# A change to a kernel

A Trainium2 kernel in raw Bass. Each change is traced through the code before it is run; then its result is given, and at the end why.

## The inputs

From the reference program:

~~~python
D_MODEL = 1024
BATCH = 1
SEQ = 256
DEPTH = 2
N_MIXERS = 3
NORM_EPS = 1e-6
ROPE_THETA = 500000.0
NEG_INF = -1e30
POS_OFFSET_MAX = 4096
DILATED_PAIRS = ((128, 1), (512, 4), (2048, 16))
A_GROUPS = len(DILATED_PAIRS)
A_HEAD_DIM = 128
A_HEADS = D_MODEL // A_HEAD_DIM
ROT_DIM = A_HEAD_DIM // 4
B_HEAD_DIM = 64
B_HEADS = D_MODEL // B_HEAD_DIM
B_DECAY_LORA = 64
B_ICLR_LORA = 64
B_GATE_LORA = 128
B_N_MU = 8
B_DECAY_SCALE = math.exp(-0.5)
B_GN_EPS = 64e-5
C_HEADS = D_MODEL // 64
C_Q_LORA = 384
C_KV_LORA = 128
C_NOPE = 64
C_ROPE = ROT_DIM
C_V = 64
Q_BLOCK = 128
D_FF = 2816
N_EXPERTS = 8
TOP_K = 2
D_FF_EXPERT = 3584
kernel_name = "hybrid_dilated_rwkv7_mla_moe_encoder"
~~~

The reference program's inputs, by name, type and shape:

~~~text
x: float32 [1, 256, 1024]
positions: int32 [1, 256]
ln_mix: float32 [2, 1024]
ln_ffn: float32 [2, 1024]
a_wqkv: float32 [1, 1024, 9216]
a_qk_norm: float32 [1, 2, 3, 128]
a_wo: float32 [1, 1024, 1024]
b_mu: float32 [1, 8, 1024]
b_wrkv: float32 [1, 3, 1024, 1024]
b_w0: float32 [1, 2, 1024]
b_w1: float32 [1, 2, 1024, 64]
b_w2: float32 [1, 2, 64, 1024]
b_a0: float32 [1, 2, 1024]
b_a1: float32 [1, 2, 1024, 64]
b_a2: float32 [1, 2, 64, 1024]
b_g1: float32 [1, 1024, 128]
b_g2: float32 [1, 128, 1024]
b_kk: float32 [1, 1024]
b_ka: float32 [1, 1024]
b_rk: float32 [1, 1024]
b_lnx: float32 [1, 2, 1024]
b_wo: float32 [1, 1024, 1024]
c_wa: float32 [0, 1024, 544]
c_qa_norm: float32 [0, 384]
c_kva_norm: float32 [0, 128]
c_wq_b: float32 [0, 384, 1536]
c_wkv_b: float32 [0, 128, 2048]
c_qk_norm: float32 [0, 2, 96]
c_wo: float32 [0, 1024, 1024]
f_w13: float32 [1, 1024, 5632]
f_w2: float32 [1, 2816, 1024]
m_router: float32 [1, 1024, 8]
m_w13: float32 [1, 8, 1024, 7168]
m_w2: float32 [1, 8, 3584, 1024]
~~~

## The kernel

This version passes the check below. Parts that the changes do not touch are left out, as marked.

~~~python
import collections
import math
from contextlib import ExitStack
import numpy as np
import concourse.bass as bass
from concourse import mybir
F32 = mybir.dt.float32
I32 = mybir.dt.int32
ALU = mybir.AluOpType
ACT = mybir.ActivationFunctionType
AX = mybir.AxisListType.X
P = 128
D = 1024
S = 256
T = S // P
# ... lines 16 to 24 left out
EXPERTS = 8
RH = 64
# ... lines 27 to 29 left out
COLS = (slice(0, RH), slice(RH, P))
# ... lines 31 to 54 left out
CAP = 96
OVER = 6
LIGHT = 64
RANK_AT = (0, 4, 1, 5, 2, 6, 3, 7)
IS_LIGHT = tuple(r >= 4 for r in RANK_AT)
ROOM = tuple(LIGHT if a else CAP for a in IS_LIGHT)
RUNS_AT = tuple((2 if a else 3) * (GE // 2) for a in IS_LIGHT)
RUNS0 = tuple(sum(RUNS_AT[:n]) for n in range(EXPERTS + 1))
RESULTS0 = tuple(2 + sum(1 if a and e < EXPERTS - 1 else 2 for e, a in enumerate(IS_LIGHT[:n])) for n in range(EXPERTS + 1))
# ... lines 64 to 69 left out
C_HALF = C_TIE + 64
C_ROW = C_HALF + 2
# ... lines 72 to 75 left out
C_ALL = C_FORCE + EXPERTS
U16, UOFF, L16, LOFF, UI, US, LI, LS = range(8)
def constants():
# ... lines 79 to 81 left out
    where = np.arange(S)
# ... lines 83 to 100 left out
    first, last = (i < P // 2)[:, None].astype(np.float32), (i >= P // 2)[:, None].astype(np.float32)
# ... lines 102 to 122 left out
def build(nc, x_in, xp_in, pos_in, const_in, mask_in, vec_in, rows_in, qk_rows, qk_cols, wqkv, awo, wrkv, w0, w1, w2, a0, a1, a2,
          g1, g2, bwo, fw13, fw2, router, mw13, mw2, out):
    ctx = ExitStack()
    with ctx:
        arena = ctx.enter_context(nc.sbuf_tensor("arena", [P, WORDS], F32))
        ps = ctx.enter_context(nc.psum_tensor("ps", [P, 8, 512], F32))
# ... lines 129 to 146 left out
        const = fixed.take(C_ALL)
# ... lines 148 to 193 left out
        place = m.take(T, EXPERTS + 1)
        place2 = m.take(T, 2 * EXPERTS)
# ... lines 196 to 207 left out
        pick = m.take(2, T, P)
        pickT = m.take(2, T, P)
# ... lines 210 to 213 left out
        yb = m.take(D)
# ... lines 215 to 247 left out
        def hid_block(j, t, i):
            n, h = 4 * j, down_blocks(j)
            rows, n = (hidF[0], n) if n < 16 else (hidF[1], n - 16)
# ... lines 251 to 351 left out
        pick_ok, pickT_ps, pickT_sb, picked_ps, picked_sb = (sem(n) for n in ("pick_ok", "pickT_ps", "pickT_sb", "picked_ps", "picked_sb"))
        up_ps, sge_sb, hide_sb, hidT_sb, down_ps, y_sb, back_ps, back_sb, last_half = (
            sem(n) for n in ("up_ps", "sge_sb", "hide_sb", "hidT_sb", "down_ps", "result_sb", "back_ps", "back_sb", "last_half"))
# ... lines 355 to 450 left out
        filled = [sum(32 if v < MOE0 else 16 for v in range(u + 1) if slot_in_turn[v] == r) for u, r in enumerate(slot_in_turn)]
        before_it = [max((v for v in range(u) if slot_in_turn[v] == r), default=None) for u, r in enumerate(slot_in_turn)]
# ... lines 453 to 462 left out
        def down_quarter(j, i, n):
            h = down_blocks(j)
            return unit(DN0 + j)[:, 0:2 * h * D].rearrange("p (k n) -> p k n", n=D)[:, h * i:h * i + h, 512 * n:512 * n + 512]
        for n, plan in enumerate(plans):
            for kind, g, u in plan:
                if kind == "down":
                    free[u] = (down_ps, n * (GE // 2) + g + 1)
                elif IS_LIGHT[n]:
                    free[u] = (up_ps, RUNS0[n] + g + 1)
                else:
# ... lines 473 to 478 stand in the diff
            return stat[:, 2 + t:3 + t]
        def qk_tile(n, t):
            return n // 9 * 12 + n % 9 // 3 * 4 + n % 3 * 2 + t
        def tile_half(n, t, half):
            if n % 3 < 2:
                return qn[:, n % 3, t].rearrange("p h d -> p (h d)")[:, 256 * half:256 * half + 256]
            return v[:, t, n % 9 // 3, 256 * half:256 * half + 256]
        def piece_home(eng, k):
            t, cols = k // 2, slice(k % 2 * 512, k % 2 * 512 + 512)
            eng.wait_ge(back_sb, RETURNED - 4 + k + 1)
            eng.dma_start(out[t * P:(t + 1) * P, cols], x[:, t, cols]).then_inc(out_done, 16)
        @block.sync
        def _(sp):
# ... lines 492 to 498 left out
            def ff_unit(kind, u, w13, wd, ff, rows=512):
# ... lines 500 to 502 left out
                else:
                    n = rows // P
                    s = unit(u)[:, 0:n * D].rearrange("p (k n) -> p k n", n=D)
                    halves(u, (s[:, 0:n // 2], s[:, n // 2:n]), (wd[:, 0:n // 2], wd[:, n // 2:n]))
            def wait_free(u):
                if u < U_QKV:
                    back = u - RQ_SLOTS
                elif u < U_QKV + R:
# ... lines 511 to 519 left out
            for u in range(U_QKV):
# ... lines 521 to 523 left out
                if u == 6:
                    sp.dma_start(const[:, C_TRI:C_ALL], const_in[:, C_TRI:C_ALL]).then_inc(in_mask, 16)
                    sp.dma_start(amask.rearrange("p t n -> p (t n)"), mask_in).then_inc(in_mask, 16)
                hg, g, kind = u // 9, u % 9 // 3, u % 3
                col = (kind * GROUPS + g) * D + hg * 512
# ... lines 529 to 547 left out
            def lora_params(q):
                c = q * RQ
                for j, (wj, w_bias) in enumerate(((w2[0], w0[0]), (w2[1], w0[1]), (a2[0], a0[0]), (a2[1], a0[1]))):
                    sp.dma_start(par_l[0:LORA, j], wj[:, c:c + RQ]).then_inc(in_par, 16)
                    sp.dma_start(par_l[LORA:LORA + 1, j], w_bias[c:c + RQ].unsqueeze(0)).then_inc(in_par, 16)
            sp.wait_ge(x_done, 4)
            for j, w in enumerate((w1[0], w1[1], a1[0], a1[1])):
# ... lines 555 to 560 left out
            def expert_unit(u, e):
                kind, g, _ = plans[(u - MOE0) // U_EXPERT][(u - MOE0) % U_EXPERT]
                tiled_unit(u, (mw13 if kind == "up" else mw2)[bass.ds(e, 1), g])
# ... lines 564 to 577 left out
            def diagonal_blocks(q):
# ... lines 579 to 581 left out
                for b in range(8):
                    c = slice(b * BLK, (b + 1) * BLK)
# ... lines 584 to 587 left out
                for half, dst in ((slice(0, RH), lin), (slice(RH, P), lin_x)):
# ... lines 589 to 598 left out
                for b in range(8):
                    c = slice(b * BLK, (b + 1) * BLK)
# ... lines 601 to 628 left out
            def first_free(u):
                slot = slot_of(u)
# ... lines 631 to 655 left out
            with sp.Fori(0, OVER) as j:
                with sp.If(j < many):
# ... lines 658 to 669 left out
                    for t in range(T):
                        sp.wait_ge(back_sb, j * 4 + (RETURNED + 2 * t + 2))
# ... lines 672 to 674 left out
        def _(pe):
            mm = pe.matmul
            def run(o, pairs, **kw):
                for n, (a, b) in enumerate(pairs):
                    last = mm(o, a, b, start=(n == 0), stop=(n == len(pairs) - 1))
                return last
# ... lines 681 to 813 left out
            for hg in range(HG):
# ... lines 815 to 916 left out
                def scores(j):
# ... lines 918 to 924 left out
                    run(ps[:, bank, S + P:512], [(qT[:, 2, h, q], kT[:, 2, h, q])]).then_inc(sc_ps, 1)
# ... lines 926 to 980 left out
            run(ps[:, 2, 0:S], [(lg1[:, k, :], MIXES[5][2][:, k, :]) for k in range(KB)]).then_inc(mix_ps, 1)
            def project(c):
# ... lines 983 to 987 left out
                run(ps[:, 6 + c % 2, :], [(MIXES[5 + j][2][:, k, t * P:(t + 1) * P], w[:, k, :]) for k in range(KB)]).then_inc(rkv_ps, 1)
# ... lines 989 to 1085 left out
            def chain_of(q, late):
                turn = [17 * late]
                def four(done, of, by, width=P, rows=slice(0, P), cols=slice(0, P)):
                    bank = 5 + turn[0] % 3
                    turn[0] += 1
                    if width == RH:
                        cols = slice(0, RH)
# ... lines 1093 to 1101 left out
            def head_turn(q):
# ... lines 1103 to 1219 left out
                for t in range(T):
                    last = run(ps[:, bank, t * RQ:(t + 1) * RQ], [(sgT[:, t * P:(t + 1) * P], par_g[q % 2])])
# ... lines 1222 to 1278 left out
            def out_part(n, ks):
                for t in range(T):
                    for k in ks:
                        mm(ps[:, 4 + 2 * n + t, :], moT[:, k, t * P:(t + 1) * P], w[n][:, k, :], start=(k == 0), stop=False)
# ... lines 1283 to 1295 left out
            def router_logits(t):
                for k in range(KB):
# ... lines 1298 to 1301 left out
                    last = mm(ps[:, 4 + 2 * t, 0:EXPERTS], hT[:, k, t * P:(t + 1) * P], rw[:, k, :], start=(k == 0), stop=(k == KB - 1))
                last.then_inc(lg_ps, 1)
            for t in range(T):
                for n in range(2):
                    if (t, n) == (1, 1):
                        x_transposes(0, (x_done, 6))
                    for k in (6, 7):
                        last = mm(ps[:, 4 + 2 * n + t, :], moT[:, k, t * P:(t + 1) * P], w[n][:, k, :], start=False, stop=(k == KB - 1))
# ... lines 1310 to 1315 left out
            run(ps[:, 5, 0:EXPERTS], [(tri(US), chosen[:, 0, :])])
            run(ps[:, 5, EXPERTS:2 * EXPERTS], [(tri(US), chosen[:, 1, :]), (ones, chosen[:, 0, :])]).then_inc(place_ps, 1)
            run(ps[:, 6, 0:EXPERTS], [(ones, chosen[:, 0, :]), (ones, chosen[:, 1, :])]).then_inc(place_ps, 1)
            def pick_transposes(c, b, chosen):
                pe.wait_ge(pick_ok, chosen * 2)
                for t in range(T):
                    last = pe.transpose(ps[:, 4, t * P:(t + 1) * P], pick[:, b, t, :], ident)
                last.then_inc(pickT_ps, 1)
            def gather_half(b, half, width, back=None):
                if half and back is not None:
                    pe.wait_ge(pickT_sb, back)
                for k in range(4):
                    f = (4 * half + k) * P
                    last = run(ps[:, (7, 4)[half], k * P:k * P + width], [(xn[:, t, f:f + P], pick[:, b, t, 0:width]) for t in range(T)])
                last.then_inc(picked_ps, 1)
            def scatter(results, b, back, width):
                pe.wait_ge(y_sb, results)
                pe.wait_ge(pickT_sb, back)
                for k in range(4):
                    t, h = k // 2, k % 2
                    run(ps[:, (4, 7, 0, 1)[k], :], [(pickT[0:width, b, t, :], yb[0:width, h * 512:(h + 1) * 512])]).then_inc(back_ps, 1)
            def expert(n, runs, results, light, c, b, plan, landed, between=None):
                per = 2 if light else 3
                def down_halves(g, w, first, end, rest=None):
                    for k in range(4):
                        if k == 2 and rest is not None:
                            rest()
                        for a, r in enumerate(COLS):
                            last = mm(ps[r, 5, :], hidT[:, g % 2, k, 0:64], w[:, k, a * 512:(a + 1) * 512],
                                      start=(first and k == 0), stop=(end and k == 3), skip_group_check=True)
                    return last
                def down_quarters(g, w, first, end):
                    for k in range(4):
                        for a, r in enumerate(QUADS):
                            last = mm(ps[r, 6, 0:256], hidT[:, g % 2, k, 64:CAP], w[:, k, a * 256:(a + 1) * 256],
# ... lines 1351 to 1353 left out
                for kind, g, u in plan:
                    by_half = n is EXPERTS - 1 and u == MOE_END - 1
                    if by_half:
                        pe.wait_ge(last_half, 16)
                    else:
                        landed(u)
                    if kind == "up":
                        w = unit(u).rearrange("p (k n) -> p k n", n=512)
# ... lines 1362 to 1367 stand in the diff
                            for a, r in enumerate(COLS):
                                last = mm(ps[r, g % 4, 0:256], picked[:, b, k, 0:64], w[:, k, a * 256:(a + 1) * 256], start=(k == 0), stop=(k == KB - 1))
                        last.then_inc(up_ps, 1)
                        pair.append(w)
                        if g % 2 and not light:
                            if p >= 2:
                                pe.wait_ge(hide_sb, runs + (3 * (p - 2) + 3))
                            if between is not None:
                                bank_back(n, p)
                            for k in range(KB):
                                for a, r in enumerate(QUADS):
                                    last = mm(ps[r, (7, 4)[p % 2], 0:256], picked[:, b, k, 64:CAP], pair[a % 2][:, k, a // 2 * 256:a // 2 * 256 + 256],
                                              start=(k == 0), stop=(k == KB - 1))
                            last.then_inc(up_ps, 1)
                        if g % 2:
                            pair = []
                            if between is not None:
                                between(p)
                    else:
                        w = unit(u).rearrange("p (k n) -> p k n", n=D)
                        first, end = g == 0, g == GE // 2 - 1
                        pe.wait_ge(hidT_sb, n * (GE // 2) + (g + 1))
                        if first:
                            pe.wait_ge(y_sb, results)
                        if light:
                            down_halves(g, w, first, end, (lambda: landed(u)) if by_half else None).then_inc(down_ps, 1)
                        elif end:
                            down_halves(g, w, first, end)
                            down_quarters(g, w, first, end).then_inc(down_ps, 1)
                        else:
                            down_quarters(g, w, first, end)
                            down_halves(g, w, first, end).then_inc(down_ps, 1)
            pe.wait_ge(rms_xn, 6)
# ... lines 1401 to 1408 stand in the diff
                elif p and n:
                    pe.wait_ge(back_sb, 4 * (n - 1) + (1, 2, 3, None, None, 4)[p - 1])
# ... lines 1411 to 1417 stand in the diff
                        pe.wait_ge(pickT_sb, n)
                    elif k == 2:
                        pe.wait_ge(back_sb, 4 * e + 1)
                    elif k == 3 and n + 1 < EXPERTS:
                        pe.wait_ge(picked_sb, 2 * (n + 1) + 1)
                    elif k == 3:
                        pe.wait_ge(back_sb, 4 * e + 2)
                    t, h = k // 2, k % 2
                    run(ps[:, (4, 7)[p % 2], :], [(pickT[0:ROOM[e], e % 2, t, :], yb[0:ROOM[e], h * 512:(h + 1) * 512])]).then_inc(back_ps, 1)
                elif p in (3, 4) and n + 1 < EXPERTS:
                    if p == 3:
                        pe.wait_ge(pick_ok, 2 * (n + 2))
                    if n:
                        pe.wait_ge(back_sb, 4 * (n - 1) + (p - 1))
                    gather_half((n + 1) % 2, p - 3, ROOM[n + 1])
                elif p == 6:
                    if n + 1 < EXPERTS:
                        pe.wait_ge(picked_sb, 2 * (n + 1) + 2)
                    else:
                        pe.wait_ge(back_sb, RETURNED - 5)
                    pick_transposes(n + 1, n % 2, n + 1)
            for n in range(EXPERTS):
                expert(n, RUNS0[n], RESULTS0[n], IS_LIGHT[n], n + 1, n % 2, plans[n], lambda u: arrived(pe, u), lambda p: side_work(n, p))
            pe.wait_ge(back_sb, RETURNED - 4)
# ... lines 1442 to 1450 stand in the diff
                with pe.If(j < many):
                    def landed(u):
                        pe.wait_ge(slot_full[slot_of(u)], j * (16 * over_uses[slot_of(u)]) + filled[u])
                    n = j + EXPERTS
                    pe.wait_ge(back_sb, j * 4 + RETURNED)
# ... lines 1456 to 1458 left out
                    expert(n, j * UPS + RUNS0[FULL], j * 2 + RESULTS0[FULL], False, n + 1, 0, over_plan, landed)
                    scatter(j * 2 + (RESULTS0[FULL] + 2), 0, j + (EXPERTS + 1), CAP)
        @block.scalar
        def _(act):
            act.dma_start(const[:, 0:C_TRI], const_in[:, 0:C_TRI]).then_inc(in_const, 16)
# ... lines 1464 to 1481 left out
            def heads_in(b):
                act.wait_ge(oT_ps, b + 1)
                for f in range(2):
                    last = act.activation(oT[:, 2 * b + f, :].rearrange("p (l q r) -> p r q l", q=4, r=4),
                                          ps[:, TURN_BANK[b], f * S:(f + 1) * S].rearrange("p (r q l) -> p r q l", r=4, q=4), ACT.Copy)
# ... lines 1487 to 1491 left out
            for hg in range(HG):
                def move(n, t):
                    kind, g = n % 3, n % 9 // 3
                    if kind < 2 and n >= hg * 9:
                        c = qk_tile(n, t)
                        act.wait_ge(qkT_ps, c + 1)
                        act.activation((qT, kT)[kind][:, g, :, t * P:(t + 1) * P],
                                       ps[:, 2 + c % 2, :].rearrange("p (h n) -> p h n", h=4), ACT.Copy,
# ... lines 1500 to 1511 left out
                def copy_first(n):
# ... lines 1513 to 1515 left out
                    act.activation(first_sum, ps[:, n % 2, 0:256], ACT.Copy, scale=x_scale(0)).then_inc(copied, 1)
                def copy_mid(n):
                    act.wait_ge(proj_ready, product(n, "S2"))
                    act.activation(mid_sum, ps[:, n % 2, 0:256], ACT.Copy, scale=x_scale(1)).then_inc(copied, 1)
                def copy_late(n):
                    act.wait_ge(proj_ready, product(n, "S1"))
                    act.activation(late_sum, ps[:, n % 2, 0:256], ACT.Copy, scale=x_scale(1)).then_inc(copied, 1)
                def copy_out(n):
                    act.wait_ge(proj_ready, product(n, "S4"))
                    act.activation(tile_half(n, 0, 1), ps[:, n % 2, 0:256], ACT.Copy, scale=x_scale(0)).then_inc(copied, 1)
# ... lines 1526 to 1529 left out
                for n in range(hg * 10, hg * 9 + 9):
                    if n == 0:
                        for t in range(T):
                            act.wait_ge(proj_ready, t + 1)
                            act.wait_ge(rms_rt, t + 1)
                            act.activation(qn[:, 0, t].rearrange("p h d -> p (h d)"), ps[:, 2 * t, :], ACT.Copy, scale=x_scale(t)).then_inc(copied, 1)
# ... lines 1536 to 1564 left out
                for j in range(8):
# ... lines 1566 to 1569 left out
                    act.activation(pT[:, c % 2].rearrange("p a b -> p (a b)"), ps[:, 2, :], ACT.Copy).then_inc(pT_sb, 1)
                    if hg == 0:
                        if j == 1:
                            copy_mid(9)
                        elif j == 3:
                            copy_late(9)
                        elif j == 4:
                            copy_first(10)
                        elif j == 5:
# ... lines 1579 to 1582 left out
            def ff_copied(dst, bank, count):
                act.wait_ge(proj_ready, count)
                act.activation(dst, ps[:, bank, 0:256], ACT.Copy).then_inc(copied, 1)
# ... lines 1586 to 1589 left out
            def ff_turned_in(i):
                act.wait_ge(turned_ps, i + 1)
                act.activation(hid_rows(i).rearrange("p f s -> p (f s)"), ps[:, 2 + i % 2, :], ACT.Copy).then_inc(turned_in, 1)
# ... lines 1593 to 1612 left out
            act.activation(down_first, ps[:, DOWN_BANK["P1"], :], ACT.Copy).then_inc(copied, 1)
# ... lines 1614 to 1622 left out
            act.activation(xn2[:, 1, 512:D], x[:, 1, 512:D], ACT.Square, accum_out=stat[:, 56:57]).then_inc(half_ss, 1)
# ... lines 1624 to 1627 left out
            def project_out(c):
                act.wait_ge(rkv_ps, c + 1)
                bank = 4 + c if c < 4 else 6 + c % 2
                act.activation(rkv[:, c // 4, c % 2, (c // 2 % 2) * 512:(c // 2 % 2 + 1) * 512], ps[:, bank, :], ACT.Copy).then_inc(rkv_sb, 1)
            for c in range(4):
                project_out(c)
            for j in range(5):
                act.wait_ge(mix_ps, j + 1)
                rows = COLS[j % 2] if j < 4 else slice(0, P)
                dst = loraT[(0, 2, 1, 3)[j]][0:LORA, :] if j < 4 else sgT
                f = (ACT.Tanh, ACT.Copy, ACT.Tanh, ACT.Copy, ACT.Sigmoid)[j]
                act.activation(dst, ps[rows, j // 2, 0:S], f).then_inc(mix_sb, 1)
# ... lines 1640 to 1658 left out
            def operands_out(q, i):
                b = 2 * (i % 2)
                act.wait_ge(tA.ps, at_set(q, i))
                act.activation(ar_of(q, i).rearrange("p a b c -> p (a b c)"), ps[:, b, :], ACT.Copy).then_inc(tA.sb, 1)
                act.wait_ge(tB.ps, at_set(q, i))
                act.activation(bk[i].rearrange("p a b c -> p (a b c)"), ps[:, b + 1, :], ACT.Copy).then_inc(tB.sb, 1)
            def system_out(q, i):
# ... lines 1666 to 1669 left out
                act.activation(Xs[:, m0:m0 + 4, :].rearrange("p (a f) n -> p a f n", f=2),
                               ps[:, b:b + 2, 0:S].rearrange("p f (a n) -> p a f n", a=2), ACT.Copy).then_inc(X.sb, 1)
            def values_out(q, i):
# ... lines 1673 to 1675 left out
                act.activation(z0l[d] if i % 2 else z0e[d], src, ACT.Copy).then_inc(z0.sb, 1)
            def head_turn(q):
                nq = q + 1 if q + 1 < NQ else None
                at = [0]
                def out_of(s, late, d, dst, width=P, cols=None):
                    bank = 5 + at[0] % 3
                    at[0] += 1
                    if s:
                        cols = cols or slice(0, width)
                        act.wait_ge(s.ps, chain(q, late, d))
                        act.activation(dst[:, :, cols], ps[:, bank, 0:4 * width].rearrange("p (a b) -> p a b", b=width)[:, :, cols], ACT.Copy).then_inc(s.sb, 1)
# ... lines 1687 to 1689 left out
                for d in range(2):
                    out_of(ET, 0, d, ETm[d], cols=block_span(q, 0, 1 - d, BLK))
                    out_of(E, 0, d, Em[d], cols=block_span(q, 0, d, BLK))
# ... lines 1693 to 1696 left out
                for d in range(2):
                    out_of(E2T, 0, d, E2Tm[d], cols=block_span(q, 0, 1 - d, 2 * BLK))
# ... lines 1699 to 1715 left out
                out_of(ET, 1, 0, ETm[0], cols=block_span(q, 1, 1, BLK))
                out_of(E, 1, 0, Em[0], cols=block_span(q, 1, 0, BLK))
                at[0] = 21
                out_of(ET, 1, 1, ETm[1], cols=block_span(q, 1, 0, BLK))
                out_of(E, 1, 1, Em[1], cols=block_span(q, 1, 1, BLK))
                for d in range(2):
                    out_of(z1, 1, d, zl[d][0], RH)
                for d in range(2):
                    out_of(E2T, 1, d, E2Tm[d], cols=block_span(q, 1, 1 - d, 2 * BLK))
                act.wait_ge(gate_ps, q + 1)
                act.wait_ge(head_done, q + 1)
                act.activation(gate.rearrange("p t n -> p (t n)"), ps[:, 5 + 29 % 3, :], ACT.Copy).then_inc(gate_sb, 1)
# ... lines 1728 to 1731 left out
                act.activation(y_sum.rearrange("p t n -> p (t n)"), ps[:, 4, :], ACT.Copy).then_inc(Y.sb, 1)
# ... lines 1733 to 1759 left out
            for b in range(4):
# ... lines 1761 to 1764 left out
                act.activation(moT[:, 2 * b:2 * b + 2, :].rearrange("p a s -> p (a s)"), ps[:, b, :], ACT.Copy).then_inc(oT_sb, 1)
            def x_turned_out(t):
                for b in (2, 3):
                    act.wait_ge(x_turned, 4 * t + b + 1)
                    act.activation(hT[:, 2 * b:2 * b + 2, t * P:(t + 1) * P],
                                   ps[:, b, :].rearrange("p (f s) -> p f s", f=2)[:, :, t * P:(t + 1) * P], ACT.Copy).then_inc(x_turned_sb, 1)
            rms_squares(3, d_b.rearrange("p k s -> p (k s)")[:, 0:D], (x_done, 6, 8), x_turned_out)
            for t in range(T):
                act.wait_ge(rms_rt, 6 + t + 1)
                act.activation(xn[:, t, :], x[:, t, :], ACT.Copy, scale=stat[:, 14 + t:15 + t]).then_inc(rms_xn, 1)
            act.wait_ge(lg_soft, 1)
            act.activation(logits.rearrange("p a b -> p (a b)"), logits.rearrange("p a b -> p (a b)"), ACT.Exp).then_inc(lg_soft, 1)
            def pickT_out(c, b):
                act.wait_ge(pickT_ps, c)
                act.activation(pickT[:, b].rearrange("p t n -> p (t n)"), ps[:, 4, 0:S], ACT.Copy).then_inc(pickT_sb, 1)
            def expert(n, runs, light, before_last=None):
                per = 2 if light else 3
# ... lines 1782 to 1784 left out
                    act.wait_ge(up_ps, runs + (j + 1))
                    if j >= 2:
                        act.wait_ge(hide_sb, runs + (j - 1))
                    act.activation(sg_e[RH:P, j % 2, :], ps[0:RH, bank, 0:256], ACT.Silu).then_inc(sge_sb, 1)
                if before_last:
# ... lines 1790 to 1797 stand in the diff
            for k in (0, 2):
                piece_home(act, k)
            act.wait_ge(order_ok, 2)
            many = act.value_load(over_i[0:1, 0:1], min_val=0, max_val=OVER)
            with act.Fori(0, OVER) as j:
                with act.If(j < many):
# ... lines 1804 to 1806 left out
        def _(dve):
# ... lines 1808 to 1817 left out
            def rms_scale(n, t, xn):
                dve.wait_ge(rms_ss, n * T + t + 1)
                c = 4 * n + t
                dve.tensor_scalar(stat[:, c:c + 1], stat[:, c:c + 1], 1.0 / D, EPS, ALU.mult, ALU.add).then_inc(rms_ms, 1)
                dve.wait_ge(rms_rt, n * T + t + 1)
                dve.tensor_scalar(xn[:, t, :], x[:, t, :], stat[:, c + 2:c + 3], None, ALU.mult).then_inc(rms_xn, 1)
            def rms_gain(n, t, gain, dst, banks):
                for b in range(4):
                    dve.wait_ge(rms_tp, 8 * n + 4 * t + b + 1)
                    for f in range(2):
                        k = 2 * b + f
                        dve.tensor_scalar(dst[:, k, t * P:(t + 1) * P], ps[:, banks[b], f * S + t * P:f * S + (t + 1) * P],
                                          vec[:, gain * KB + k:gain * KB + k + 1], None, ALU.mult).then_inc(rms_h, 1)
            def add_and_norm(n, add, xn, gain, dst, banks):
# ... lines 1832 to 1835 left out
                rms_gain(n, 0, gain, dst, banks)
                add(1, 1)
                rms_scale(n, 1, xn)
                rms_gain(n, 1, gain, dst, banks)
# ... lines 1840 to 1842 left out
            for t in range(T):
                dve.wait_ge(rms_ss, t + 1)
                dve.tensor_scalar(stat[:, t:t + 1], stat[:, t:t + 1], 1.0 / D, EPS, ALU.mult, ALU.add).then_inc(rms_ms, 1)
# ... lines 1846 to 1851 left out
            link(dve.tensor_tensor(ang[:, 1], const[:, C_FREQ:C_FREQ + 16].unsqueeze(1).broadcast_to([P, T, 16]),
                                   posf.unsqueeze(2).broadcast_to([P, T, 16]), ALU.mult))
# ... lines 1854 to 1891 left out
            def scaled_tile(n, t):
                if n % 3 < 2:
# ... lines 1894 to 1896 left out
                    dve.tensor_tensor(qn[:, n % 3, t], qn[:, n % 3, t],
                                      stat[:, b + 4:b + 8].unsqueeze(2).broadcast_to([P, 4, HEAD]), ALU.mult).then_inc(proj_taken, 1)
# ... lines 1899 to 1972 left out
            def add_to_x(n0, banks):
                def add(t, h):
                    dve.wait_ge(wo_ps, n0 + 2 * t + h + 1)
                    dve.tensor_tensor(x[:, t, h * 512:(h + 1) * 512], x[:, t, h * 512:(h + 1) * 512], ps[:, banks[2 * h + t], :], ALU.add).then_inc(x_done, 1)
# ... lines 1977 to 2102 left out
            dve.tensor_scalar(stat[:, 9:10], stat[:, 9:10], 1.0 / D, stat[:, 57:58], ALU.mult, ALU.add).then_inc(rms_ms, 1)
# ... lines 2104 to 2184 left out
            def inverse_rows(q, lo, hi):
# ... lines 2186 to 2190 left out
                inv, rows = corners(inv_room), corners(lin_room)
                for i in range(lo, hi):
                    p = prod[:, 0:2 * i * i].rearrange("p (b k j) -> p b k j", b=2, j=i)
                    link(dve.tensor_tensor(p, inv[:, :, 0:i, 0:i].rearrange("p b j k -> p b k j"),
                                           rows[:, :, i, 0:i].unsqueeze(2).broadcast_to([P, 2, i, i]), ALU.mult))
                    link(dve.tensor_reduce(inv[:, :, i, 0:i], p, AX, ALU.add))
            def times(dst, a, b):
                p = prod.rearrange("p (i k j) -> p i k j", i=HB, k=HB)
                link(dve.tensor_tensor(p, b.rearrange("p j k -> p k j").unsqueeze(1).broadcast_to([P, HB, HB, HB]),
                                       a.unsqueeze(2).broadcast_to([P, HB, HB, HB]), ALU.mult))
# ... lines 2201 to 2210 left out
            def head_turn(q):
# ... lines 2212 to 2217 left out
                def step_u(n, late, d, a):
                    r = (slice(RH, P), slice(0, RH))[d]
# ... lines 2220 to 2222 left out
                def chain_step(s, n, late):
                    for d in range(2):
                        z = zl[d] if late else ze[d]
                        if s is z2:
                            dve.wait_ge(z1.sb, chain(q, late, d))
                            step(s, n + d, late, d, z[1], z[0])
                        elif s is z3:
# ... lines 2230 to 2250 left out
                for d in range(2):
                    for f in range(2):
                        r = slice(f * RH, f * RH + RH)
                        dve.tensor_tensor(S0[d][r, f::2, :], ps[r, 5 + 16 % 3, 2 * d * RH:2 * (d + 1) * RH].rearrange("p (a n) -> p a n", a=2),
                                          pm[q % 2][d][r].unsqueeze(2).broadcast_to([RH, 2, RH]), ALU.mult).then_inc(St.sb, 1)
# ... lines 2256 to 2310 left out
            def spread(n):
                return per_head(n).unsqueeze(3).broadcast_to([P, T, 4, RH])
# ... lines 2313 to 2321 left out
            dve.tensor_scalar(small[:, 24:32], small[:, 24:32], 1.0 / RH, GN_EPS, ALU.mult, ALU.add).then_inc(gn_last, 1)
            dve.wait_ge(gn_last, 2)
            link(dve.tensor_tensor(heads(y), heads(y), spread(32), ALU.mult))
            link(dve.tensor_tensor(y, y, last_row[0], ALU.mult))
            link(dve.tensor_tensor(y, y, last_row[1], ALU.add))
# ... lines 2327 to 2337 stand in the diff
            dve.memset(yb[:, 0:512], 0.0).then_inc(y_sb, 1)
            dve.memset(yb[:, 512:D], 0.0).then_inc(y_sb, 1)
            dve.wait_ge(in_router, 16)
            dve.tensor_tensor(rw, rw, vec[:, 3 * KB:4 * KB].unsqueeze(2).broadcast_to([P, KB, EXPERTS]), ALU.mult).then_inc(router_ok, 1)
            add = add_to_x(4, (4, 5, 6, 7))
# ... lines 2343 to 2347 left out
            def mean_square(t):
                dve.wait_ge(rms_ss, 6 + t + 1)
                dve.tensor_scalar(stat[:, 12 + t:13 + t], stat[:, 12 + t:13 + t], 1.0 / D, EPS, ALU.mult, ALU.add).then_inc(rms_ms, 1)
# ... lines 2351 to 2364 left out
            other = logits.unsqueeze(2).broadcast_to([P, T, EXPERTS, EXPERTS])
            own = logits.unsqueeze(3).broadcast_to([P, T, EXPERTS, EXPERTS])
            tie = const[:, C_TIE:C_TIE + 64].rearrange("p (a b) -> p a b", a=8)
            link(dve.tensor_tensor(cmp_a, other, own, ALU.is_gt))
            link(dve.tensor_tensor(cmp_b, other, own, ALU.is_equal))
            link(dve.tensor_tensor(cmp_b, cmp_b, tie.unsqueeze(1).broadcast_to([P, T, EXPERTS, EXPERTS]), ALU.mult))
# ... lines 2371 to 2374 left out
            p8 = place[:, :, 0:EXPERTS]
# ... lines 2376 to 2378 left out
            choose(0, lambda t: place[:, t, 0:1])
            top = stat[:, 40:42]
            link(dve.tensor_reduce(top, logits, AX, ALU.max))
            dve.tensor_tensor(logits, logits, top.unsqueeze(2).broadcast_to([P, T, EXPERTS]), ALU.subtract).then_inc(lg_soft, 1)
# ... lines 2383 to 2386 left out
            link(dve.tensor_tensor(logits, logits, top.unsqueeze(2).broadcast_to([P, T, EXPERTS]), ALU.mult))
            def in_turn(dst, src):
                n = src.shape[1]
                link(dve.tensor_tensor(cmp_a[:, 0:n], turn_of.unsqueeze(1).broadcast_to([P, n, EXPERTS, EXPERTS]),
                                       src.unsqueeze(2).broadcast_to([P, n, EXPERTS, EXPERTS]), ALU.mult))
                link(dve.tensor_reduce(dst, cmp_a[:, 0:n], AX, ALU.add))
            def turns():
# ... lines 2394 to 2396 left out
                link(dve.tensor_tensor(keyed, counts, const[:, C_FORCE:C_FORCE + E], ALU.max))
                other, own = keyed.unsqueeze(1).broadcast_to([P, E, E]), keyed.unsqueeze(2).broadcast_to([P, E, E])
                link(dve.tensor_tensor(cmp_a[:, 0], other, own, ALU.is_gt))
                link(dve.tensor_tensor(cmp_b[:, 0], other, own, ALU.is_equal))
# ... lines 2401 to 2403 left out
                link(dve.tensor_tensor(turn_of, rank.unsqueeze(1).broadcast_to([P, E, E]),
                                       const[:, C_RANK:C_RANK + E].unsqueeze(2).broadcast_to([P, E, E]), ALU.is_equal))
                in_turn(expert_at[:, 0:1], const[:, C_ROW:C_ROW + E].unsqueeze(1))
                dve.tensor_copy(expert_no, expert_at[:, 0]).then_inc(order_ok, 1)
                in_turn(place2[:, :, 0:E], p8)
                link(dve.tensor_copy(p8, place2[:, :, 0:E]))
                in_turn(comb[:, :, 1:E + 1], logits)
                link(dve.tensor_copy(comb[:, :, E + 1:2 * E + 1], comb[:, :, 1:E + 1]))
            def overflow_list():
                E, n = EXPERTS, OVER
                link(dve.tensor_copy(expert_at[:, 1], expert_at[:, 0]))
                in_turn(keyed.unsqueeze(1), counts.unsqueeze(1))
                for h in range(2):
                    over = full_e[:, 0, h * E:(h + 1) * E]
                    room = const[:, C_ROOM + h * E:C_ROOM + (h + 1) * E]
                    link(dve.tensor_tensor(place2[:, :, h * E:(h + 1) * E], p8, room.unsqueeze(1).broadcast_to([P, T, E]), ALU.subtract))
                    link(dve.tensor_tensor(over, keyed, room, ALU.is_gt))
                    link(dve.tensor_tensor(cmp_b[:, h], tie, over.unsqueeze(1).broadcast_to([P, E, E]), ALU.mult))
# ... lines 2422 to 2425 left out
                for j in range(n):
                    link(dve.scalar_tensor_tensor(full_e[:, 2], full_e[:, 1], float(j), full_e[:, 0], ALU.is_equal, ALU.mult))
                    link(dve.tensor_tensor(full_e[:, 3], full_e[:, 2], const[:, C_ROW:C_ROW + 2 * E], ALU.mult))
# ... lines 2429 to 2432 left out
            def gain_of(half, width):
                return vec[:, 3 * KB + 4 * half:3 * KB + 4 * half + 4].unsqueeze(2).broadcast_to([P, 4, width])
            def picked_half(c, b, half, width):
                dve.wait_ge(picked_ps, c * 2 + (half - 1))
                dve.tensor_tensor(picked[:, b, 4 * half:4 * half + 4, 0:width], ps[:, (7, 4)[half], :].rearrange("p (k n) -> p k n", k=4)[:, :, 0:width],
                                  gain_of(half, width), ALU.mult).then_inc(picked_sb, 1)
            def picked_out(c, b, width):
                for half in range(2):
                    picked_half(c, b, half, width)
# ... lines 2442 to 2448 stand in the diff
            def add_back(c, weight):
                for n in range(4):
                    t, h = n // 2, n % 2
                    cols = slice(h * 512, (h + 1) * 512)
                    dve.wait_ge(back_ps, c * 4 + (n - 3))
                    dve.scalar_tensor_tensor(x[:, t, cols], ps[:, (4, 7, 0, 1)[n], :], weight(t), x[:, t, cols], ALU.mult, ALU.add).then_inc(back_sb, 1)
# ... lines 2455 to 2471 left out
            def expert(n, runs, light, side=None):
                per = 2 if light else 3
                for p in range(GE // 2):
                    for i in range(per):
# ... lines 2476 to 2479 left out
                        if i == 1:
# ... lines 2481 to 2484 left out
                            if light:
                                last.then_inc(hidT_sb, 1)
                        elif i == 2:
                            dve.wait_ge(hide_sb, runs + (j + 1))
                            last_turned(p).then_inc(hidT_sb, 1)
                    if side is not None:
                        side(n, p)
                if light:
                    return
                dve.wait_ge(down_ps, n * (GE // 2) + GE // 2)
                dve.wait_ge(back_ps, n * 4)
                for a, r in enumerate(QUADS):
# ... lines 2497 to 2509 stand in the diff
                    overflow_list()
            picked_out(1, 0, CAP)
            turns()
            for n in range(EXPERTS):
# ... lines 2514 to 2520 stand in the diff
            many = dve.value_load(over_i[0:1, 0:1], min_val=0, max_val=OVER)
# ... lines 2522 to 2528 stand in the diff
                    dve.wait_ge(out_done, j * 32 + 96)
                    dve.memset(over_f, 0.0)
        @block.gpsimd
        def _(pool):
            n_step = 0
# ... lines 2534 to 2547 left out
            for hg in range(HG):
                for j in range(18):
# ... lines 2550 to 2555 left out
                    def along(r):
                        return r.unsqueeze(1).broadcast_to([P, 4, r.shape[-1]])
# ... lines 2558 to 2586 left out
            def spread(n):
                return per_head(n).unsqueeze(3).broadcast_to([P, T, 4, RH])
            def row_of(a, n):
                return a[:, n, :].unsqueeze(1).broadcast_to([P, T, RQ])
            def rkv_of(n, q):
                return rkv[:, n, :, q * RQ:(q + 1) * RQ]
            def add_up(n, src):
# ... lines 2594 to 2597 left out
                link(pool.tensor_tensor(per_head(n).unsqueeze(3), v[:, :, :, 0:1], v[:, :, :, 1:2], ALU.add))
# ... lines 2599 to 2627 left out
            def group_norm(q):
                y, row, qs = y_sum, rowsB[q % 2], slice(q * RQ, (q + 1) * RQ)
# ... lines 2630 to 2658 left out
def kernel(**inputs):
# ... lines 2660 to 2665 left out
    given = {
        "x": a["x"][0],
        "xp": a["x"][0].reshape(16, 4, 4, D).transpose(2, 1, 0, 3).reshape(S, D),
# ... lines 2669 to 2689 left out
~~~

## The check

Each version is built for the chip and then run in the instruction-level simulator with its race detector on. The run must end, and the outputs must be finite and agree with the reference within bounds. A version can fail by a data race, a semaphore race, a deadlock, NaN or inf, wrong values, a read of memory that it has not written, or a refusal by the build. The simulator fills memory that was never written with NaN and refuses most reads of bytes that still belong to an earlier tile. The race detector takes semaphore waits and drains, with what follows from them, as order. Queue order serves between TensorE's matmuls and transposes, except in the row-tile case below; on another engine it does not order a compute instruction's write after an earlier compute instruction's read, whatever the distance. It also counts as data races, when nothing orders them, two engines on one PSUM bank and 32-partition quadrant, reads included; two matmuls from different row tiles of one tiling mode into one bank and quadrant; and two Pool instructions in which different Q7 cores both read or both write the same 16 partitions, the cores being counted from each operand's start partition. A wait on an engine's compute instruction covers its earlier compute instructions. Most reads of SBUF or PSUM bytes last written under another tensor's name are refused, padding included.

## Change 1, to the kernel above

~~~diff
--- before.py
+++ after.py
@@ -473,6 +473,7 @@
                     free[u] = (up_ps, RUNS0[n] + 3 * (g // 2) + 3)
         RETURNED = 4 * EXPERTS
         LAST_BANK = (4, 7, 0, 1)
+        ROW_BANKS = (4, 3, 7, 1)
         over_plan = expert_plan(MOE_END)
         over_uses = [slot_in_turn[MOE_END:].count(r) for r in range(R)]
         def x_scale(t):
@@ -1362,6 +1363,8 @@
                         p = g // 2
                         if p >= 2:
                             pe.wait_ge(hide_sb, runs + (per * (p - 2) + g % 2 + 1))
+                        if g % 2 and between is not None:
+                            odd_bank_back(n, p)
                         for k in range(KB):
                             if g == 0 and k % 4 == 0:
                                 pe.wait_ge(picked_sb, c * 2 + (k // 4 - 1))
@@ -1401,8 +1404,17 @@
             pe.wait_ge(pick_ok, 2)
             gather_half(0, 0, CAP)
             gather_half(0, 1, CAP)
+            def rows_back(e, t, banks):
+                for a, r in enumerate(COLS):
+                    last = mm(ps[:, banks[2 * t + a], :], pickT[r, e % 2, t, :], yb[r, 0:512], start=True, stop=True)
+                last.then_inc(back_ps, 2)
+            def odd_bank_back(n, p):
+                if p in (1, 2) and n and IS_LIGHT[n - 1]:
+                    pe.wait_ge(back_sb, 4 * (n - 1) + 2 * p)
             def bank_back(n, p):
-                if p == 0 and n:
+                if p in (1, 2) and n and IS_LIGHT[n - 1]:
+                    pe.wait_ge(back_sb, 4 * (n - 1) + 2 * p)
+                elif p == 0 and n:
                     pe.wait_ge(back_sb, 4 * (n - 1))
                 elif p in (4, 5) and n + 1 < EXPERTS:
                     pe.wait_ge(picked_sb, 2 * (n + 1) + (p - 3))
@@ -1411,7 +1423,12 @@
             def side_work(n, p):
                 if p and not IS_LIGHT[n]:
                     pe.wait_ge(hide_sb, RUNS0[n] + 3 * (p - 1) + 3)
-                if p in (0, 1, 2, 5) and n:
+                if n and IS_LIGHT[n - 1] and p < T:
+                    if p == 0:
+                        pe.wait_ge(y_sb, RESULTS0[n])
+                        pe.wait_ge(pickT_sb, n)
+                    rows_back(n - 1, p, ROW_BANKS)
+                elif p in (0, 1, 2, 5) and n and not IS_LIGHT[n - 1]:
                     k, e = (0, 1, 2, None, None, 3)[p], n - 1
                     if k == 0:
                         pe.wait_ge(y_sb, RESULTS0[n])
@@ -1442,9 +1459,8 @@
             pe.wait_ge(pickT_sb, EXPERTS)
             pe.wait_ge(hide_sb, RUNS0[FULL])
             pe.wait_ge(y_sb, RESULTS0[FULL])
-            for k in range(4):
-                t, h = k // 2, k % 2
-                run(ps[:, LAST_BANK[k], :], [(pickT[0:ROOM[-1], (EXPERTS - 1) % 2, t, :], yb[0:ROOM[-1], h * 512:(h + 1) * 512])]).then_inc(back_ps, 1)
+            for t in range(T):
+                rows_back(EXPERTS - 1, t, LAST_BANK)
             pe.wait_ge(order_ok, 2)
             many = pe.value_load(over_i[0:1, 0:1], min_val=0, max_val=OVER)
             with pe.Fori(0, OVER) as j:
@@ -1790,8 +1806,12 @@
                     before_last()
                 act.wait_ge(down_ps, n * (GE // 2) + GE // 2)
                 act.wait_ge(back_ps, n * 4)
-                for a, r in enumerate(COLS[:1] if n is EXPERTS - 1 else COLS):
-                    last = act.activation(yb[0:RH, a * 512:(a + 1) * 512], ps[r, 5, :], ACT.Copy)
+                if light:
+                    cols = slice(0, 256 if n is EXPERTS - 1 else 512)
+                    last = act.activation(yb[:, cols], ps[:, 5, cols], ACT.Copy)
+                else:
+                    for a, r in enumerate(COLS):
+                        last = act.activation(yb[0:RH, a * 512:(a + 1) * 512], ps[r, 5, :], ACT.Copy)
                 last.then_inc(y_sb, 1)
             for n in range(EXPERTS):
                 expert(n, RUNS0[n], IS_LIGHT[n], lambda: pickT_out(n + 1, n % 2))
@@ -2327,11 +2347,14 @@
             link(dve.tensor_tensor(y, y, b_[q % 2], ALU.add))
             dve.wait_ge(gate_sb, NQ)
             dve.tensor_tensor(mixo[:, :, q * RQ:(q + 1) * RQ], y, gate, ALU.mult).then_inc(head_done, 1)
-            def choose(b, where, used=None):
+            def choose(b, where, light=False, used=None):
                 if used is not None:
                     dve.wait_ge(picked_ps, used)
+                slot = const[:, C_ROW:C_ROW + P].unsqueeze(1)
+                if light:
+                    slot = const[:, C_ROW:C_ROW + LIGHT].unsqueeze(1).broadcast_to([P, 2, LIGHT])
                 for t in range(T):
-                    dve.tensor_scalar(pick[:, b, t, :], const[:, C_ROW:C_ROW + P], where(t), None, ALU.is_equal).then_inc(pick_ok, 1)
+                    dve.tensor_scalar(pick[:, b, t, :].rearrange("p (a n) -> p a n", a=slot.shape[1]), slot, where(t), None, ALU.is_equal).then_inc(pick_ok, 1)
             link(dve.memset(ones, 1.0))
             dve.memset(comb, 0.0)
             dve.memset(place, 4.0 * S)
@@ -2442,7 +2465,7 @@
             def piece_back(e, k, bank=(4, 7, 4, 7)):
                 t, h = k // 2, k % 2
                 cols = slice(h * 512, (h + 1) * 512)
-                dve.wait_ge(back_ps, 4 * e + k + 1)
+                dve.wait_ge(back_ps, 4 * e + (2 * t + 2 if IS_LIGHT[e] else k + 1))
                 if e:
                     dve.wait_ge(back_sb, 4 * (e - 1) + k + 1)
                 dve.scalar_tensor_tensor(x[:, t, cols], ps[:, bank[k], :], comb[:, t, e + 1:e + 2], x[:, t, cols], ALU.mult, ALU.add).then_inc(back_sb, 1)
@@ -2497,13 +2520,17 @@
                     last = dve.tensor_copy(yb[RH:CAP, a * 256:(a + 1) * 256], ps[r, 6, 0:256])
                 last.then_inc(y_sb, 1)
             def side_work(n, p):
-                if p in (0, 1, 2, 5) and n:
+                if n and IS_LIGHT[n - 1]:
+                    if p < T:
+                        piece_back(n - 1, 2 * p + 1, ROW_BANKS)
+                        piece_back(n - 1, 2 * p, ROW_BANKS)
+                elif p in (0, 1, 2, 5) and n:
                     piece_back(n - 1, (0, 1, 2, None, None, 3)[p])
                 if n + 1 < EXPERTS:
                     if p == 1:
                         if n:
                             dve.wait_ge(pickT_ps, n)
-                        choose((n + 1) % 2, lambda t: place[:, t, n + 1:n + 2])
+                        choose((n + 1) % 2, lambda t: place[:, t, n + 1:n + 2], IS_LIGHT[n + 1])
                     elif p in (3, 4):
                         picked_half(n + 2, (n + 1) % 2, p - 3, ROOM[n + 1])
                 if n == 1 and p == 5:
@@ -2514,7 +2541,7 @@
                 expert(n, RUNS0[n], IS_LIGHT[n], side_work)
             dve.wait_ge(down_ps, EXPERTS * (GE // 2))
             dve.wait_ge(back_ps, RETURNED - 4)
-            dve.tensor_copy(yb[0:RH, 512:D], ps[COLS[1], 5, :]).then_inc(y_sb, 1)
+            dve.tensor_copy(yb[:, 256:512], ps[:, 5, 256:512]).then_inc(y_sb, 1)
             for k in range(4):
                 piece_back(EXPERTS - 1, k, LAST_BANK)
             dve.wait_ge(order_ok, 2)
@@ -2522,7 +2549,7 @@
             with dve.Fori(0, OVER) as j:
                 with dve.If(j < many):
                     e = dve.value_load(over_i[0:1, bass.ds(j + 1, 1)], min_val=0, max_val=2 * EXPERTS - 1)
-                    choose(0, lambda t: place2[:, t, bass.ds(e, 1)], j * 2 + 2 * EXPERTS)
+                    choose(0, lambda t: place2[:, t, bass.ds(e, 1)], used=j * 2 + 2 * EXPERTS)
                     picked_out(j + (EXPERTS + 1), 0, CAP)
                     expert(j + EXPERTS, j * UPS + RUNS0[FULL], False)
                     add_back(j + (EXPERTS + 1), lambda t: comb[:, t, bass.ds(e + 1, 1)])
~~~

### Trace

1. The hunks in order.
- H1: new `ROW_BANKS = (4, 3, 7, 1)`.
- H2: PE calls `odd_bank_back(n, p)` before the up matmuls of odd `g`, which write bank `g % 4` (1 or 3).
- H3: new `rows_back` (two matmuls on partitions `COLS[0]` and `COLS[1]` of `pickT` and `yb[:, 0:512]`, one `back_ps += 2`); new `odd_bank_back`; a new first branch in `bank_back`.
- H4: PE `side_work` returns a light expert at p = 0, 1 through `rows_back`.
- H5: the last expert's return uses `rows_back` with `LAST_BANK`.
- H6: ACT copies all 128 partitions of bank 5 into `yb[:, 0:512]` for a light expert, `0:256` for the last.
- H7: `choose` doubles the 64 slot numbers for a light expert.
- H8: `piece_back` waits `back_ps >= 4e + 2t + 2` for light `e`.
- H9: DVE `side_work` adds a light expert's pieces in the order 1, 0, 3, 2.
- H10: DVE copies `ps[:, 5, 256:512]` into `yb[:, 256:512]`.
- H11: `used=` becomes a keyword.

2. Constants. `RANK_AT = (0, 4, 1, 5, 2, 6, 3, 7)` makes n = 1, 3, 5, 7 light. Every expert after a light one (n = 2, 4, 6) is heavy with `per = 3`. `GE` is left out; `p == 6` is used, so p runs at least to 6. `RESULTS0` gives 1 result per light expert below 7 and 2 for expert 7: one ACT increment and one DVE increment.

3. Values. `down_halves` writes `ps[r, 5, :]` from `w[:, k, a * 512:(a + 1) * 512]`, so partitions 0:64 hold columns 0:512 and partitions 64:128 hold columns 512:1024 for slots 0..63. H6 keeps that layout in `yb[:, 0:512]`. H7 sets `pick[p, a * 64 + n] = (C_ROW[n] == place)` for a = 0, 1, so after the transpose `pickT` rows 64:128 repeat rows 0:64. In `rows_back`, a = 1 contracts `pickT[64:128]` with `yb[64:128, 0:512]` into `banks[2t + 1]`, and `piece_back` adds `bank[k]` with k = 2t + h to columns of half h. The indices agree. `gather_half` for a light expert reads `pick[..., 0:64]` only, unchanged in content.

4. Legality and first writes. The doubled `slot` has shape [P, 2, 64], matching the rearranged `pick`; the heavy case is [P, 1, 128]. Both matmul operands start at partition 0 or 64 together, as the Trainium skill, TensorE page, asks of a row tile position. The two row tiles go to banks 4 and 3, 7 and 1, or 4 and 7, 0 and 1: never the same bank. `yb[64:128, 0:512]` is written by H6 or H10 before `y_sb` reaches `RESULTS0[n]`, under the name `arena`.

5. PE `rows_back` at n = 2, e = 1, p = 0: banks 4 and 3. Is either still read? Bank 4 was last read by `pickT_out`, covered by `pe.wait_ge(pickT_sb, n)`. Bank 3 was read by Silu and the hide step of expert 1; `y_sb >= RESULTS0[2]` follows ACT's wait on `down_ps`, whose matmuls waited on `hidT_sb`. That chain closes it. p = 1: banks 7 and 1 held the runs of p = 0, and `pe.wait_ge(hide_sb, RUNS0[n] + 3 * (p - 1) + 3)` covers all three of them.

6. Reuse of those banks. At p = 1, g = 3 writes bank 3 and the quad matmuls write bank 4; both wait `back_sb >= 4 + 2 = 6`. DVE side p = 0 adds pieces 1 and 0, raising `back_sb` from 4 to 6. At p = 2, g = 5 writes bank 1 and the quads write bank 7 after `back_sb >= 8`, reached by DVE side p = 1. At p = 0 `bank_back` still waits `back_sb >= 4`, the last piece of expert 0 in bank 7. For n = 4 the numbers are 14 and 16, for n = 6 they are 22 and 24. No cycle: DVE side p = 0 needs `back_ps >= 6`, which PE issues before g = 2.

7. Reordered pieces and `x`. For e = 1, piece 1 waits `back_sb >= 2` and piece 0 `>= 1`; expert 0 went in order 0..3, so these are the same columns. For e = 2, piece 0 waits `back_sb >= 5`, which is now expert 1's piece 1, while piece 0 of expert 1 is increment 6. Is `x[:, 0, 0:512]` then unordered? The same instruction waits `back_ps >= 9`, a PE matmul in n = 3, behind PE's wait `back_sb >= 8` at n = 2, p = 2. The order follows through PE. Piece 2 (wait 7, written at 8) closes the same way.

8. `back_ps` in steps of 2. Light waits are 4e + 2 and 4e + 4; `act.wait_ge(back_ps, n * 4)` and `RETURNED - 4 = 28` are reached exactly. For e = 7 the waits are 30, 30, 32, 32. One engine increments, and matmuls complete in program order per the TensorE page. Each wait is met by one increment.

9. The end of expert 7, PSUM bank 5. Before the change ACT read `ps[COLS[0], 5, :]` (quadrants 0, 1) and DVE read `ps[COLS[1], 5, :]` (quadrants 2, 3). Now ACT reads `ps[:, 5, 0:256]` and DVE reads `ps[:, 5, 256:512]`, both over all four quadrants. Does a wait separate them? ACT waits `down_ps >= 7 * (GE // 2) + GE // 2` and `back_ps >= 28`. DVE waits `down_ps >= EXPERTS * (GE // 2)` and `back_ps >= RETURNED - 4 = 28`. These are the same two values. Neither engine waits on `y_sb` for the other's copy.

10. Could DVE's earlier waits imply ACT's copy? DVE's `expert(7, ...)` is light and returns before the `down_ps` wait that follows its loop; its waits on ACT concern the Silu steps, which precede ACT's copy. Could ACT's imply DVE's? `before_last` waits `pickT_ps >= 8`, and the `down_ps` chain reaches only DVE's `hidT_sb` increments, which precede DVE's copy. A chain through either copy would have to pass `y_sb`, and PE waits for `RESULTS0[FULL]` only after its last down matmul. The Trainium skill, PSUM page, states that a ScalarE read and a VectorE read on one bank and quadrant collide even at disjoint columns, and the check counts this pair as a data race.

11. Remaining places. The final `rows_back` follows `y_sb`, `hide_sb`, `pickT_sb` and `back_sb >= 28`, so banks 4, 7, 0, 1 are free. H11 passes `used` to the right parameter with `light=False`. ACT's wider write of `yb[64:128, 0:512]` follows `back_ps >= 4n`, the last PE read of `yb`; DVE's earlier write to `yb[RH:CAP]` precedes that read through `y_sb`.

12. Weighing. Values, counts and the banks of `ROW_BANKS` close on printed lines. The two unordered reads of bank 5 at the end of expert 7 remain, and no schedule supplies an ordering wait. The run is expected to reach that point and be stopped by a PSUM bank conflict between ACT and DVE.

Verdict before the run: it fails with a data race (chance of passing: 4 in 100).

### Result

The version failed with a data race.

~~~text
PsumBankConflict: PSUM bank conflict (core 0): DVE READ(ps) and the earlier Activation READ(ps) both use PSUM bank 5, partitions 0-31, and nothing orders them: the earlier instruction is Activation instruction #683 and engine DVE is only synchronized with Activation instructions through #681.
Prior Instruction I-12315 : ACT Activation wait:S[back_ps]>=28 out=[dt.float32@arena_set+42458:[[57040, 128], [1, 256]]] in=[dt.float32@ps_set+2560:[[4096, 128], [1, 256]], 0, 1, 0] func=ActivationFunctionType.Copy  update:S[result_sb]++1
Current Instruction I-15709 : DVE TensorCopy wait:S[back_ps]>=28 out=[dt.float32@arena_set+42714:[[57040, 128], [1, 256]]] in=[dt.float32@ps_set+2816:[[4096, 128], [1, 256]]]  update:S[result_sb]++1
~~~

## Trying a fix

Step 9 already found this fault. ACT instruction #683 (`ps_set+2560`, columns 0:256) and DVE's `TensorCopy` (`ps_set+2816`, columns 256:512) both read bank 5 on 128 partitions, each after only `back_ps` >= 28 and the `down_ps` total. A repair can give each engine its own quadrants.

~~~diff
--- before.py
+++ after.py
@@ -1808,6 +1808,6 @@
                 act.wait_ge(back_ps, n * 4)
                 if light:
-                    cols = slice(0, 256 if n is EXPERTS - 1 else 512)
-                    last = act.activation(yb[:, cols], ps[:, 5, cols], ACT.Copy)
+                    rows = COLS[0] if n is EXPERTS - 1 else slice(0, P)
+                    last = act.activation(yb[rows, 0:512], ps[rows, 5, :], ACT.Copy)
                 else:
                     for a, r in enumerate(COLS):
@@ -2542,5 +2542,5 @@
             dve.wait_ge(down_ps, EXPERTS * (GE // 2))
             dve.wait_ge(back_ps, RETURNED - 4)
-            dve.tensor_copy(yb[:, 256:512], ps[:, 5, 256:512]).then_inc(y_sb, 1)
+            dve.tensor_copy(yb[COLS[1], 0:512], ps[COLS[1], 5, :]).then_inc(y_sb, 1)
             for k in range(4):
                 piece_back(EXPERTS - 1, k, LAST_BANK)
~~~

ACT now reads partitions 0:64 of bank 5 and DVE 64:128, so the quadrants are disjoint without a new wait. Together they still fill `yb[:, 0:512]` in the layout that `rows_back` reads, and `y_sb` still rises twice. Both writes follow `back_ps >= 28`, after the earlier reads of `yb`. The remaining risk is a fault in the final return or overflow loop that the early stop hid; the printed waits there appear to close. Chance of passing: 88 in 100.

The patched version passed the check.

The run confirms that the patch cures the bank 5 conflict and that the final return and the overflow loop hid no fault that the check finds; the patched version was not run on a chip. The split into `COLS[0]` and `COLS[1]` adds no wait, so the two copies may still overlap, and `rows_back` keeps its layout. Of the change, only the split by columns of the last two copies is given up; the row-tiled return stays. The two hunks were tested only together. Parts of the overflow loop are left out of the listing, so the try's remark that its waits appear to close rests on the pass and not on printed lines alone.

## Why change 1 failed

The deciding rule comes from the check and from the Trainium skill, "PSUM — Partial Sum Buffer": two engines may not use one bank and 32-partition quadrant at once, reads and disjoint columns included. Before the change these copies were protected by their split on partitions, `COLS[:1]` for ACT against `COLS[1]` for DVE, which needed no wait between them.

On a chip, overlapping reads of this kind end with status 1004 and mostly wrong data according to that page; this version was not run on a chip.

The trace in hindsight. The forecast before the first run was right. Steps 9 and 10 decided it, and both hold: the first names the shared quadrants and equal wait values, the second applies the bank and quadrant rule. Step 10's account of DVE's earlier waits rested partly on left-out lines of DVE's `expert`; the message settles that no order reached ACT's copy. Step 5's chain through `hidT_sb` and `hide_sb` also rested partly on left-out lines, and step 2 inferred the range of p without `GE`. Step 12's statement that the banks of `ROW_BANKS` close on printed lines therefore says more than step 5 showed. The patched version keeps the bank reuse of steps 5 and 6 and the reordered pieces of step 7 unchanged, and its pass settles them for the checker only.

To carry over. When a change re-splits the evacuation of one PSUM bank between ScalarE and VectorE, list the 32-partition quadrants each copy touches. A split by columns shares the quadrants, so the two copies must be ordered, by a wait of one on the other or by a chain of waits through another engine. A split on quadrant boundaries needs no such order.
